# A change to a kernel

A Trainium2 kernel in Tile. Each change is traced through the code before it is run; then its result is given, and at the end why.

## The inputs

From the reference program:

~~~python
D_MODEL = 1024
BATCH = 1
SEQ = 256
DEPTH = 2
N_A_LAYERS = DEPTH // 2
N_B_LAYERS = DEPTH - N_A_LAYERS
D_FF = 256 * ((8 * D_MODEL // 3 + 255) // 256)
CONV_WIDTH = 3
HEAD_DIM = 64
N_HEADS = D_MODEL // (2 * HEAD_DIM)
Q_BLOCK = 128
EPS = 1e-6
LAMBDA_STD = 0.1
DEPTH_2 = 1
A_HEADS = 4
A_DK = 128
A_DV = 128
A_CHUNK = 64
A_QK_W = A_HEADS * A_DK
A_V_W = A_HEADS * A_DV
B_HEADS = 8
B_KV_GROUPS = 2
B_HPG = B_HEADS // B_KV_GROUPS
B_HEAD_DIM = 64
B_Q_W = B_HEADS * B_HEAD_DIM
B_KV_W = B_KV_GROUPS * B_HEAD_DIM
CMP_LEN = 32
CMP_STRIDE = 16
CMP_HIDDEN = 256
SEL_LEN = 64
SEL_TOPK = 16
WINDOW = 512
FORCE_SCORE = 1e4
NEG = -1e30
ROPE_THETA = 500000.0
ROT_DIM = B_HEAD_DIM // 4
D_FF_2 = 4 * D_MODEL
IN_SIZES = [A_QK_W, A_QK_W, A_V_W, A_V_W,
            B_Q_W, 6 * B_KV_W, 3 * B_HEADS,
            2 * D_MODEL]
N_IN = int(sum(IN_SIZES))
SPLIT_POINTS = [int(v) for v in np.cumsum(IN_SIZES)[:-1]]
_drawn_inputs = setup_inputs
def setup_inputs(seed=0):
    out = dict(first_inputs(seed))
    for name, value in second_inputs(seed + 1).items():
        if name != "x":
            out[name + "_2"] = value
    return out
def setup_inputs(seed=0):
    import zlib
    import numpy as np
    out = dict(_drawn_inputs(seed))
    spreads = {}
    factors = {'g_kv': 3.3,
     'g_subln': 4.71,
     'norm1_g_2': 7.3,
     'lb_param_2': 4.169,
     'hgrn_norm_g_2': 8.0,
     'cmp_pe_k_2': 23.133,
     'cmp_pe_v_2': 50.597,
     'cmp_w1_k_2': 3.743,
     'cmp_w2_k_2': 3.594,
     'norm2_g_2': 16.845,
     'final_g_2': 7.725}
    for name, (base, spread) in spreads.items():
        noise = np.random.default_rng([zlib.crc32(name.encode()), seed]).standard_normal(out[name].shape)
        drawn = base * np.exp(spread * noise) if base else spread * noise
        out[name] = __import__('jax').numpy.asarray(drawn.astype(out[name].dtype))
    for name, factor in factors.items():
        out[name] = (out[name] * factor).astype(out[name].dtype)
    return out
~~~

## The kernel

This version passes the check below. Parts that the changes do not touch are left out, as marked.

~~~python
import math
from contextlib import ExitStack, contextmanager
import numpy as np
import concourse.bass as bass
import concourse.tile as tile
from concourse import mybir
from concourse._compat import with_exitstack
F32 = mybir.dt.float32
F32R = mybir.dt.float32r
BF16 = mybir.dt.bfloat16
I32 = mybir.dt.int32
U8 = mybir.dt.uint8
AF = mybir.ActivationFunctionType
OP = mybir.AluOpType
AX = mybir.AxisListType
P = 128
T = 256
D = 1024
KD = D // P
FT = 22
FT2 = 32
LAG = 8
HB = 13
EPS = 1e-6
NEG = -1e30
LAMBDA_INIT = 0.8 - 0.6 * math.exp(-0.3)
MAGIC = 1.5 * 2.0 ** 23
PI_F = 3.1415925
GELU_C = math.sqrt(2.0 / math.pi)
C_ID, C_NEG, C_TRI, C_UP, C_IND, C_CADD, C_CBIN, C_FREQ, C_HH = 0, 128, 256, 384, 512, 514, 546, 578, 586
C_WC, C_SUB, C_NG, C_PE, C_W2K, C_W2V, C_LAM, C_N = 598, 622, 624, 752, 784, 1040, 1168, 1424
def _two_pi_parts():
    rest, parts = 2.0 * math.pi, []
    for _ in range(3):
        e = 2.0 ** (math.floor(math.log2(rest)) - 7)
        parts.append(math.floor(rest / e) * e)
        rest -= parts[-1]
    return parts + [rest]
TWO_PI_PARTS = _two_pi_parts()
# ... lines 40 to 44 left out
    same = i[:, None] // 64 == i[None, :] // 64
# ... lines 46 to 48 left out
    for tb in range(2):
# ... lines 50 to 58 left out
    def add(n, w=1024, src="w", side=False):
        for _ in range(n // 2):
            chunks.append((src, pos[src], w, side))
            pos[src] += 1
    def ffn(nf, per, nq=2):
        add(4 * nq, side=True)
        add(LAG * per - 4 * nq)
        for f in range(LAG, nf, 2):
            add(2 * per)
            add(2)
        add(LAG)
    ffn(FT, 2, 1)
    add(8, side=True)
# ... lines 72 to 80 left out
    add(4, w=792, src="kv")
    add(4)
    add(4, w=792, src="kv")
# ... lines 84 to 91 left out
    def __init__(self, c, h, l):
        self.c, self.h, self.l = c, h, l
class Stream:
    RAW = 3
    SLOTS = 10
# ... lines 97 to 101 left out
        self.chunks, _ = _plan()
# ... lines 103 to 110 left out
    def load(self, fine=0):
        while self.loaded < (fine or self.n) and self.loaded < self.RAW + self.n_lo // 2:
            c = self.loaded
            src, i, w, _ = self.chunks[c]
            t = self.raw_pool.tile([P, 2, 1024], F32, name=f"raw{c}", tag="raw")
            ap = self.srcs[src][i]
            if fine:
                for k in range(2):
                    self.nc.sync.dma_start(t[:, k, :w], ap[:, k])
            else:
                self.nc.sync.dma_start(t[:, :, :w], ap)
            self.raw[c] = t
            self.loaded += 1
    def views(self, i, part):
        c, s = divmod(i, 2)
        _, _, w, side = self.chunks[c]
        r, d = self.raw[c], self.parts[i][part]
        if not side:
            return r[:, s, :w], d[:, :w]
        return (r[:, :, s * 512:s * 512 + 512].rearrange("p s (k c) -> p s k c", k=4),
                d.rearrange("p (k s c) -> p s k c", k=4, s=2))
    def hi(self):
        i = self.n_hi
        if i >= 2 * self.n or (i >= self.SLOTS and i - self.SLOTS not in self.free):
            return False
        self.load()
        if i // 2 not in self.raw:
            return False
        self.parts[i] = tuple(self.hl_pool.tile([P, 1024], F32R, name=f"{t}{i}", tag=t) for t in ("wh", "wl"))
        r, h = self.views(i, 0)
        self.nc.scalar.activation(h, r, AF.Copy)
        self.n_hi += 1
        return True
    def lo(self):
        i = self.n_lo
        if i >= self.n_hi:
            return False
        r, h = self.views(i, 0)
        _, l = self.views(i, 1)
        self.nc.vector.tensor_tensor(l, r, h.bitcast(F32), op=OP.subtract)
        self.n_lo += 1
        self.load()
        return True
    def pump(self, n=1):
        for _ in range(n):
            self.hi()
            self.lo()
    def take(self, n=1):
        out = []
        for c in range(self.taken, self.taken + n):
            while self.n_lo < 2 * c + 2:
                k = self.n_lo
                self.pump()
                assert self.n_lo > k, c
            (h0, l0), (h1, l1) = self.parts[2 * c], self.parts[2 * c + 1]
            out.append(Chunk(c, (h0, h1), (l0, l1)))
        self.taken += n
        return out
    def done(self, ch, s=None):
        for k in (0, 1) if s is None else (s,):
            self.free.add(2 * ch.c + k)
@with_exitstack
def tile_model(ctx: ExitStack, tc: tile.TileContext, w, wkv, x_in, gains, cst_in, pos_in, lbp, out):
    nc = tc.nc
    pool = ctx.enter_context(tc.tile_pool(name="sb", bufs=1))
    raw_pool = ctx.enter_context(tc.tile_pool(name="raw", bufs=Stream.RAW))
    hl_pool = ctx.enter_context(tc.tile_pool(name="hl", bufs=Stream.SLOTS))
    psum = ctx.enter_context(tc.tile_pool(name="ps", bufs=2, space=bass.MemoryType.PSUM))
    uid = [0]
    def sb(shape, tag, dt=F32, bufs=1):
        uid[0] += 1
        return pool.tile(shape, dt, name=f"{tag}_{uid[0]}", tag=tag, bufs=bufs)
    def ps(tag, n=512):
        uid[0] += 1
        return psum.tile([P, n], F32, name=f"{tag}_{uid[0]}", tag=tag)
    def bcast(src, off, n):
        return bass.AP(tensor=src.tensor, offset=src.offset + off, ap=[[0, P], [1, n]])
    st = Stream(nc, raw_pool, hl_pool, {"w": w, "kv": wkv})
    g0 = sb([1, D], "gain", bufs=2)
    nc.gpsimd.dma_start(g0, gains[0:1, :])
    x = sb([P, 2, D], "x")
    nc.sync.dma_start(x[:, 0], x_in[0:P, :])
    cst = sb([P, C_LAM], "cst")
    nc.scalar.dma_start(cst[:, :P], cst_in[:, :P])
    ident = cst[:, C_ID:C_ID + P]
    ones = sb([1, P], "ct")
    nc.vector.memset(ones, 1.0)
# ... lines 198 to 202 left out
    def gain_load(i):
        g = sb([P, D], "gain", bufs=2)
        nc.sync.dma_start(g, bcast(gains, i * D, D))
        return g
    def rsqrt(ss, n, tag):
        k = ss.shape[-1]
        v = sb([P, k], tag + "v", bufs=2)
        r = sb([P, k], tag + "r", bufs=2)
        nc.vector.tensor_scalar(v, ss, 1.0 / n, EPS, op0=OP.mult, op1=OP.add)
        nc.gpsimd.tensor_tensor(r, v, half[:, :k], op=OP.pow)
        return r
    class Bound:
        def __init__(self, gpost, mul, gpre, kind="xt"):
            self.ids = (gpost, gpre)
            self.mul = mul
            self.kind = kind
            self.g = [None, None]
            self.xn = {}
            self.ss = {}
            self.v = {}
            self.t = {}
            self.r = {}
            self.xt = None
        def pre(self, n):
            return self.g[1][:, n * 512:(n + 1) * 512]
        def prep(self):
            for i in range(2):
                self.prep1(i)
        def prep1(self, i):
            if self.ids[i] is not None and self.g[i] is None:
                self.g[i] = gain_load(self.ids[i])
        def square(self, src, n, key):
            if n == 0:
                self.ss[key] = sb([P, 2], "ss", bufs=2)
            junk = sb([P, 512], "junk", BF16)
            nc.scalar.activation(junk, src, AF.Square, accum_out=self.ss[key][:, n:n + 1])
        def root(self, key, n):
            ss = self.ss[key]
            if n == 0:
                self.v[key] = sb([P, 2], "ssv", bufs=2)
                nc.vector.tensor_scalar(self.v[key][:, 0:1], ss[:, 0:1], 1.0 / D, EPS, op0=OP.mult, op1=OP.add)
                return
            v = self.v[key]
            nc.vector.scalar_tensor_tensor(v[:, 1:2], ss[:, 1:2], 1.0 / D, v[:, 0:1], op0=OP.mult, op1=OP.add)
            self.r[key] = sb([P, 1], "ssr", bufs=2)
            nc.gpsimd.tensor_tensor(self.r[key], v[:, 1:2], half[:, :1], op=OP.pow)
# ... lines 249 to 261 left out
        def c2(self, tb):
            if self.ids[0] is None:
                return
            r = self.r[tb]
            for n in range(2):
                c = slice(n * 512, (n + 1) * 512)
                nc.vector.scalar_tensor_tensor(x[:, tb, c], self.t[tb][:, c], r, x[:, tb, c], op0=OP.mult, op1=OP.add)
                self.square(x[:, tb, c], n, tb)
        def c0(self, tb):
            ss = sb([P, 2], "ss", bufs=2)
            v = sb([P, 2], "ssv", bufs=2)
            junk = sb([P, D], "junk", BF16)
            nc.scalar.activation(junk, x[:, tb], AF.Square, accum_out=ss[:, 0:1])
            nc.vector.tensor_scalar(v[:, 0:1], ss[:, 0:1], 1.0 / D, EPS, op0=OP.mult, op1=OP.add)
            self.r[tb] = sb([P, 1], "ssr", bufs=2)
            nc.gpsimd.tensor_tensor(self.r[tb], v[:, 0:1], half[:, :1], op=OP.pow)
        def gain(self, tb, n):
            c = slice(n * 512, (n + 1) * 512)
            nc.vector.tensor_tensor(self.xn[tb][:, c], x[:, tb, c], self.pre(n), op=OP.mult)
        def scale(self, tb, n):
            c = slice(n * 512, (n + 1) * 512)
            nc.vector.tensor_scalar(self.xn[tb][:, c], self.xn[tb][:, c], self.r[tb], None, op0=OP.mult)
        def c3a(self, tb):
            self.xn[tb] = sb([P, D], "tmp", bufs=2)
            for n in range(2):
                self.gain(tb, n)
                if self.ids[0] is not None:
                    self.root(tb, n)
        def c3b(self, tb):
            self.scale(tb, 0)
            self.scale(tb, 1)
        def c3(self, tb):
            self.c3a(tb)
            self.c3b(tb)
        def fill(self, tb):
            if self.kind is None:
                return
            if tb == 0:
                self.xt = XT(self.kind)
            self.xt.fill(tb, self.xn[tb])
    class XT:
        def __init__(self, kind):
            if kind == "xt":
                self.h = sb([P, KD, T], "xth", F32R)
                self.l = sb([P, KD, T], "xtl", F32R)
                self.tiles = None
            else:
                self.tiles = [(htile(), htile()) for _ in range(KD // 2)]
        def H(self, k, tb=None):
            v = self.h[:, k] if self.tiles is None else self.tiles[k // 2][0][:, k % 2]
            return v if tb is None else v[:, tb * P:(tb + 1) * P]
        def L(self, k, tb=None):
            v = self.l[:, k] if self.tiles is None else self.tiles[k // 2][1][:, k % 2]
            return v if tb is None else v[:, tb * P:(tb + 1) * P]
        def fill(self, tb, xn):
            cs = slice(tb * P, (tb + 1) * P)
            for hf in range(2):
                pt = ps("tr")
                for j in range(4):
                    k = hf * 4 + j
                    nc.tensor.transpose(pt[:, j * P:(j + 1) * P], xn[:, k * P:(k + 1) * P], ident)
                if self.tiles is None:
                    ks = slice(hf * 4, hf * 4 + 4)
                    v = pt.rearrange("p (k t) -> p k t", k=4)
                    nc.scalar.activation(self.h[:, ks, cs], v, AF.Copy)
                    nc.vector.tensor_tensor(self.l[:, ks, cs], v, self.h[:, ks, cs].bitcast(F32), op=OP.subtract)
                else:
                    for j in range(2):
                        h, l = (t[:, :, cs] for t in self.tiles[hf * 2 + j])
                        v = pt[:, j * 2 * P:(j + 1) * 2 * P].rearrange("p (k t) -> p k t", k=2)
                        nc.scalar.activation(h, v, AF.Copy)
                        nc.vector.tensor_tensor(l, v, h.bitcast(F32), op=OP.subtract)
    def mm(o, a, b, start, stop):
        nc.tensor.matmul(o, lhsT=a, rhs=b, start=start, stop=stop)
    def ws_piece(o, ch, s, xt, ks=range(KD)):
        ks = list(ks)
        wh, wl = ch.h[s], ch.l[s]
        for i, k in enumerate(ks):
            c = slice(k * P, (k + 1) * P)
            mm(o, wh[:, c], xt.H(k), i == 0, False)
            mm(o, wh[:, c], xt.L(k), False, False)
            mm(o, wl[:, c], xt.H(k), False, i == len(ks) - 1)
    def xs_mm(o, ah, al, bh, bl, start, stop):
        mm(o, ah, bh, start, False)
        mm(o, al, bh, False, False)
        mm(o, ah, bl, False, stop)
    def row(acc, tb, n, h, ch, s, start, stop):
        t = slice(tb * P, (tb + 1) * P)
        c = slice(n * 512, (n + 1) * 512)
        xs_mm(acc(tb, n), h[0][:, t], h[1][:, t], ch.h[s][:, c], ch.l[s][:, c], start, stop)
    def new_acc():
        t = [ps("acc", D).rearrange("p (t c) -> p t c", t=2) for _ in range(2)]
        return lambda tb, n: t[n][:, tb]
    last = {}
    def split(dst, src):
        last["act"] = nc.scalar.activation(dst[:, 0], src, AF.Copy).ins
        last["dve"] = nc.vector.tensor_tensor(dst[:, 1], src, dst[:, 0].bitcast(F32), op=OP.subtract).ins
    class Order:
        def __init__(self):
            self.at = 0
            self.prev = {}
        def mark(self, keep):
            traced = nc.cur_bb.bb.instructions
            for i in traced[self.at:]:
                if i.engine not in (nc.tensor.engine, nc.scalar.engine, nc.vector.engine, nc.gpsimd.engine):
                    continue
                if keep and i.engine in self.prev:
                    tc.add_manual_dep(
                        i, self.prev[i.engine],
                        mybir.DependencyInfo(mybir.DependencyClass.NoSync, mybir.DependencyReason.DATA),
                        reason="ordered")
                self.prev[i.engine] = i.name
            self.at = len(traced)
    order = Order()
    @contextmanager
    def ordered():
        order.mark(False)
        yield
        order.mark(True)
    def later(f):
        with tc.issue_after(last["act"]), tc.issue_after(last["dve"]):
            f()
    def htile():
        return sb([P, 2, T], "h", F32R, bufs=HB)
    def stage_ab(bd, evac, nq=2):
        xt = bd.xt
        chunks = st.take(2 * nq)
        with ordered():
            for tb in range(2):
                for q in range(nq):
                    o = ps("mm")
# ... lines 393 to 408 left out
    def silu_tok(stg):
        def f(q, tb, o):
            v = o.rearrange("p (f s t) -> p f s t", f=2, s=2)
            h = sb([P, 2, P], "h", F32, bufs=HB)
            ev = sb([P, D], "ev", bufs=2)
            s_ = ev[:, :T].rearrange("p (f t) -> p f t", f=2)
            nc.scalar.activation(s_, v[:, :, 0], AF.Silu)
            nc.vector.tensor_tensor(h, s_, v[:, :, 1], op=OP.mult)
            stg[q, tb] = h
        return f
    def relu_tok(stg):
        def f(q, tb, o):
            h = sb([P, 4, P], "h", F32, bufs=HB)
            ev = sb([P, D], "ev", bufs=2)
            nc.scalar.activation(ev[:, :512], o, AF.Relu)
            nc.vector.scalar_tensor_tensor(h.rearrange("p f t -> p (f t)"), o, 0.0, ev[:, :512], op0=OP.max, op1=OP.mult)
            stg[q, tb] = h
        return f
    def copy_tok(stg):
        def f(q, tb, o):
            h = sb([P, 4, P], "h", F32, bufs=HB)
            nc.scalar.activation(h.rearrange("p f t -> p (f t)"), o, AF.Copy)
            stg[q, tb] = h
        return f
    def ab_T(stg, per_q, f0, n=2):
        o = ps("tr").rearrange("p (s t) -> p s t", s=2)
        for i in range(n):
            q, j = divmod(f0 + i, per_q)
            for tb in range(2):
                nc.tensor.transpose(o[:, i, tb * P:(tb + 1) * P], stg[q, tb][:, j], ident)
        return o
    def ffn_evac(o):
        ev = sb([P, 4, T], "ev", bufs=2)
        s, hf = ev[:, 0], ev[:, 1]
        nc.scalar.activation(s, o[:, 0], AF.Silu)
        nc.vector.tensor_tensor(hf, s, o[:, 1], op=OP.mult)
        h = htile()
        split(h, hf)
        return h[:, 0], h[:, 1]
    def relu_evac(o):
        o = o[:, 0]
        ev = sb([P, 4, T], "ev", bufs=2)
        s, hf = ev[:, 0], ev[:, 1]
        nc.scalar.activation(s, o, AF.Relu)
        nc.vector.scalar_tensor_tensor(hf, o, 0.0, s, op0=OP.max, op1=OP.mult)
        h = htile()
        split(h, hf)
        return h[:, 0], h[:, 1]
    class Tail:
        def __init__(self, hs, chunks, acc, first, bd):
            self.hs, self.chunks, self.acc, self.first, self.bd = hs, chunks, acc, first, bd
            self.n = len(hs)
        def row(self, tb, i):
            last = i == self.n - 1
            for n in range(2):
                row(self.acc, tb, n, self.hs[i], self.chunks[i // 2], i % 2, self.first and i == 0, last)
                if last:
                    self.bd.c1(tb, self.acc(tb, n), n)
            if tb:
                st.done(self.chunks[i // 2], i % 2)
        def lead(self):
            with ordered():
                for i in range(self.n - 1):
                    self.row(0, i)
                    st.pump()
        def close(self, at=None, ahead=0):
            bd, n = self.bd, self.n
            at = n - 1 if at is None else at
            with ordered():
                for i in range(at, n):
                    self.row(0, i)
                rows = list(range(ahead, n - 1))
                for i in rows[:2]:
                    self.row(1, i)
                st.hi()
                bd.c2(0)
                bd.c3a(0)
                st.hi()
                st.lo()
                bd.c3b(0)
                for i in rows[2:4]:
                    self.row(1, i)
                    st.hi()
                    st.lo()
                for i in rows[4:]:
                    self.row(1, i)
                    st.hi()
                st.lo()
                bd.fill(0)
                self.row(1, n - 1)
                st.hi()
                st.lo()
                bd.c2(1)
                bd.c3a(1)
                st.lo()
                bd.c3b(1)
                while st.lo():
                    pass
    def tail(hs, chunks, acc, first, bd):
        t = Tail(hs, chunks, acc, first, bd)
        t.lead()
        t.close()
    def ffn(bd, nf, per, out_bd, hooks, nq=2):
        stg = {}
        stage_ab(bd, (silu_tok if per == 2 else relu_tok)(stg), nq)
        xt = bd.xt
        evac = ffn_evac if per == 2 else relu_evac
        acc = new_acc()
        na = 4 * nq // per
        pq = 4 // per
        hs = [None] * nf
        late = list(range(0, na, 2))
        def ab_pair(f0):
            o = ab_T(stg, pq, f0)
            for i in range(2):
                h = htile()
                split(h, o[:, i])
                hs[f0 + i] = (h[:, 0], h[:, 1])
        pend = []
        for f in range(na, nf):
            with ordered():
                o = ps("mm").rearrange("p (s t) -> p s t", s=2)
                for g in range(per):
# ... lines 532 to 534 left out
                    ch, s = pend.pop(0)
                    ws_piece(o[:, g], ch, s, xt)
                    st.pump()
                    st.done(ch, s)
# ... lines 539 to 556 left out
        tail(hs[nf - LAG:], st.take(LAG // 2), acc, False, out_bd)
    def conv(bd, out_bd):
        stg = {}
        stage_ab(bd, copy_tok(stg))
        xt = bd.xt
        got = {}
        def get(p):
            n = q = p // 2
            if q not in got:
                if n < 4:
                    got[n] = ab_T(stg, 4, 2 * n)
                else:
                    o = got[n] = ps("mm").rearrange("p (s t) -> p s t", s=2)
# ... lines 570 to 574 left out
                    if n == 4:
                        nc.scalar.activation(u2, o[:, 0], AF.Copy)
            return u2 if p == 8 else got[q][:, p % 2]
        u2 = sb([P, T], "u2")
        zs = [None] * KD
# ... lines 580 to 597 left out
        acc = new_acc()
        tail(zs, st.take(4), acc, True, out_bd)
    def section(o, xt, tb, chunks, n, at=None):
        for k in range(KD):
            if at and k in at:
                at[k]()
            ch = chunks[k // 4]
            c = slice((k % 2) * n, (k % 2 + 1) * n)
            s = (k // 2) % 2
            xs_mm(o[:, :n], xt.H(k, tb), xt.L(k, tb), ch.h[s][:, c], ch.l[s][:, c], k == 0, k == KD - 1)
    def finish(chunks, n=2):
        for ch in chunks:
            st.done(ch)
            st.pump(n)
    b0 = Bound(None, 1.0, None)
    st.load(1)
    nc.sync.dma_start(x[:, 1], x_in[P:, :])
    st.load()
    g0b = [ps("acc", D)[:, :512] for _ in range(2)]
    for n in range(2):
        mm(g0b[n], ones, g0[:, n * 512:(n + 1) * 512], True, True)
    b0.pre = lambda n: g0b[n]
    with ordered():
        b0.c0(0)
        b0.c3(0)
        st.pump(1)
        st.pump(1)
        b0.c0(1)
        b0.fill(0)
        b0.c3(1)
        st.pump(2)
    def small_constants():
# ... lines 630 to 638 left out
        nc.vector.tensor_tensor(lam_p, lam_v[:, :, 0], lam_v[:, :, 1], op=OP.mult)
        nc.vector.tensor_reduce(lam_s, lam_p, axis=AX.X, op=OP.add)
        lam_e = sb([P, 2], "lame")
        nc.scalar.activation(lam_e, lam_s, AF.Exp)
        nc.vector.tensor_tensor(neglam, lam_e[:, 1:2], lam_e[:, 0:1], op=OP.subtract)
        nc.vector.tensor_scalar(neglam, neglam, -LAMBDA_INIT, None, op0=OP.add)
# ... lines 645 to 649 left out
        for tb in range(2):
# ... lines 651 to 667 left out
    negm = cst[:, C_NEG:C_NEG + P]
# ... lines 669 to 677 left out
    def kv_gain():
        kvb.prep1(1)
    def kv_pre():
        with ordered():
            for tb in range(2):
                kvb.c0(tb)
                kvb.c3(tb)
    def kv_fill():
        for tb in range(2):
            kvb.fill(tb)
# ... lines 688 to 691 left out
    def v_part(s, tb):
        if tb == 0:
            vch[s] = st.take(2)
        o = ps("mm")
        section(o, kvt, tb, vch[s], 512)
        nc.scalar.activation(v[:, tb, s * 512:(s + 1) * 512], o, AF.Copy)
        if tb:
            finish(vch[s])
# ... lines 700 to 705 left out
    def att_kq(h):
        ch = st.take()[0]
        o = ps("mm").rearrange("p (s t) -> p s t", s=2)
        ws_piece(o[:, 0], ch, 0, kvt)
        st.pump(1)
        ws_piece(o[:, 1], ch, 1, qx)
        st.done(ch)
        kq = sb([P, 2, T], "opair", bufs=2)
        nc.scalar.activation(kq[:, 0], o[:, 0], AF.Copy)
        nc.scalar.activation(kq[:, 1], o[:, 1], AF.Copy, scale=0.125)
        st.pump(1)
        return kq
    def att_scores(h, kq):
        sc = ps("acc", D).rearrange("p (c k) -> p c k", c=2)
        for c in range(2):
            r = slice(c * 64, c * 64 + 64)
            mm(sc[:, c, 0:256], kq[r, 1, P:], kq[r, 0], True, True)
            mm(sc[:, c, 256:384], kq[r, 1, :P], kq[r, 0, :P], True, True)
        return sc
    def att_soft(h, sc):
        ev = sb([P, D], "ev", bufs=2)
        dg = sc[:, :, 128:384].rearrange("p c (a k) -> p c a k", a=2)
        nc.vector.tensor_tensor(dg, dg, negm[:, None, None, :].to_broadcast([P, 2, 2, P]), op=OP.add)
        nm = sb([P, 4], "nm", bufs=2)
        p = ev[:, :768].rearrange("p (c k) -> p c k", c=2)
        sm = sb([P, 4], "sm", bufs=2)
        spans = (slice(0, 256), slice(256, 384))
        for i, sp in enumerate(spans):
            nc.vector.tensor_reduce(nm[:, 2 * i:2 * i + 2], sc[:, :, sp], axis=AX.X, op=OP.max, negate=True)
        for i, sp in enumerate(spans):
            for c in range(2):
                q = 2 * i + c
                nc.scalar.activation(p[:, c, sp], sc[:, c, sp], AF.Exp, bias=nm[:, q:q + 1], accum_out=sm[:, q:q + 1])
        r = sb([P, 4], "smr", bufs=2)
        nc.vector.reciprocal(r, sm)
        rl = sb([P, 4], "rl", bufs=2)
        nc.vector.tensor_scalar(rl, r, neglam, None, op0=OP.mult)
        at = sb([P, D], "tmp", bufs=2)
        for i, sp in enumerate(spans):
            nc.vector.tensor_scalar(p[:, 1, sp], p[:, 1, sp], rl[:, 2 * i + 1:2 * i + 2], None, op0=OP.mult)
            nc.vector.scalar_tensor_tensor(at[:, sp], p[:, 0, sp], r[:, 2 * i:2 * i + 1], p[:, 1, sp],
                                           op0=OP.mult, op1=OP.add)
        return at
    def att_T(h):
        pt = ps("tr")
        a = aa[h]
        for j in range(3):
            nc.tensor.transpose(pt[:, j * P:(j + 1) * P], a[:, j * P:(j + 1) * P], ident)
        nc.scalar.activation(a[:, 384:768], pt[:, :384], AF.Copy)
    def att_av(h):
        aT = aa[h][:, 384:768]
        o = ps("tr")
        hc = slice(h * P, (h + 1) * P)
        mm(o[:, 0:P], aT[:, 256:], v[:, 0, hc], True, True)
        mm(o[:, P:2 * P], aT[:, 0:P], v[:, 0, hc], True, False)
        mm(o[:, P:2 * P], aT[:, P:2 * P], v[:, 1, hc], False, True)
        i = h % 2 * 2
        ss = sb([P, 2], "oss", bufs=2)
        junk = sb([P, T], "junk", BF16)
        for b in range(2):
            c = slice(b * P, (b + 1) * P)
            nc.scalar.activation(junk[:, c], o[:, c], AF.Square, accum_out=ss[:, b:b + 1])
        r = rsqrt(ss, P, "ro")
        nc.vector.tensor_tensor(opairs[h // 2][:, i:i + 2], o[:, :T].rearrange("p (a b) -> p a b", a=2),
                                r[:, :, None].to_broadcast([P, 2, P]), op=OP.mult)
    oxb = {}
    def att_out(pr):
        hh, ll = htile(), htile()
        oxb[pr] = (hh, ll)
        op = opairs[pr]
        pt = ps("tr")
        for j in range(4):
            nc.tensor.transpose(pt[:, j * P:(j + 1) * P], op[:, j], ident)
        vv = pt.rearrange("p (h t) -> p h t", h=2)
        nc.scalar.activation(hh, vv, AF.Copy, scale=gsub_s)
        nc.vector.scalar_tensor_tensor(ll, vv, gsub_s, hh.bitcast(F32), op0=OP.mult, op1=OP.subtract)
    b5 = Bound(9, 1.0, 10)
    aa = {}
    for h in range(8):
        if h in (5, 6):
            v_part(1, h - 5)
        kq = att_kq(h)
        if h == 7:
            att_out(0)
            att_out(1)
            b5.prep()
        if h >= 2:
            att_T(h - 2)
        sc = att_scores(h, kq)
        if h >= 2:
            att_av(h - 2)
        aa[h] = att_soft(h, sc)
    acc0 = [ps("mm") for _ in range(2)]
    acc1 = []
    def acc(tb, n):
        if tb and not acc1:
            acc1.extend(ps("acc", D)[:, :512] for _ in range(2))
        return (acc0, acc1)[tb][n]
    wo = Tail([None] * KD, st.take(4), acc, True, b5)
    def outs(pr):
        for k in (2 * pr, 2 * pr + 1):
            wo.hs[k] = tuple(t[:, k % 2] for t in oxb[pr])
    outs(0)
    outs(1)
    with ordered():
        wo.row(0, 0)
        wo.row(0, 1)
        att_T(6)
        wo.row(0, 2)
        att_av(6)
        wo.row(0, 3)
        att_T(7)
        wo.row(1, 0)
        st.pump()
        att_av(7)
        att_out(2)
        outs(2)
        wo.row(1, 1)
        wo.row(0, 4)
        att_out(3)
        outs(3)
        wo.row(0, 5)
        st.pump()
    wo.close(at=6, ahead=2)
    b6 = Bound(11, 0.5, 13)
    ffn(b5, FT, 2, b6, {14: b6.prep})
# ... lines 832 to 834 left out
    hd = bq[:, :, :1280].rearrange("p t (h d) -> p t h d", d=64)
    hv = lambda t: t.rearrange("p (h c) -> p h c", h=4)
    def rope(vw, tb, shape):
        ix = (slice(None), tb) + (None,) * (len(shape) - 2) + (slice(None),)
        c = cos[ix].to_broadcast(shape)
        s = sin[ix].to_broadcast(shape)
        n = len(shape) - 1
        t1 = vw[(slice(None),) * n + (slice(0, 8),)]
# ... lines 843 to 852 left out
    def proj(dst, tb, chs, n, at=None):
        o = ps("mm")
        section(o, xt, tb, chs, n, at)
        nc.scalar.activation(dst, o[:, :n], AF.Copy)
    ch_1 = st.take(2)
    ch_q = st.take(2)
    for tb in range(2):
# ... lines 860 to 866 left out
    for tb in range(2):
# ... lines 868 to 873 left out
    def dup_T(tb, starts):
        du = sb([P, 4, 2, 64], "opair", bufs=2)
        for i, h in enumerate(starts):
            nc.vector.tensor_copy(du[:, 2 * i:2 * i + 2], hd[:, tb, h:h + 2, None, :].to_broadcast([P, 2, 2, 64]))
        pt = ps("tr")
        for j in range(4):
            nc.tensor.transpose(pt[:, j * P:(j + 1) * P], du[:, j].rearrange("p a d -> p (a d)"), ident)
        return hv(pt)
    for tb in range(2):
        cs = slice(tb * P, (tb + 1) * P)
        nc.scalar.activation(cT[:, :, cs], dup_T(tb, (8, 10)), AF.Copy)
    for tb in range(2):
# ... lines 886 to 894 left out
    for tb in range(2):
# ... lines 896 to 915 left out
    for tb in range(2):
# ... lines 917 to 924 left out
    CM = 66
    def cmp_hidden(s):
        o = ps("mm")
# ... lines 928 to 947 left out
    def cmp_gelu():
        nc.vector.tensor_tensor(gl[1], gl[0], gl[0], op=OP.mult)
        nc.vector.tensor_scalar(gl[1], gl[1], 0.044715, 1.0, op0=OP.mult, op1=OP.add)
        nc.vector.tensor_tensor(gl[1], gl[1], gl[0], op=OP.mult)
        nc.scalar.activation(gl[2], gl[1], AF.Tanh, scale=GELU_C)
        nc.vector.tensor_scalar(gl[2], gl[2], 0.5, 0.5, op0=OP.mult, op1=OP.add)
        nc.vector.tensor_tensor(gl[0], gl[0], gl[2], op=OP.mult)
        ge = gl[0].rearrange("p (s m g n) -> p s m g n", s=2, m=2, g=2)
        nc.gpsimd.memset(gpad, 0.0)
        for hh in range(4):
            nc.vector.tensor_copy(gpad[:, :, :, hh, 0:15], ge[:, 1])
# ... lines 959 to 980 left out
    def cmp_scores(tb, g):
# ... lines 982 to 990 left out
        mx = sb([P, 4], "pcm")
        nc.vector.tensor_tensor(t_, ov, ca[:, None, :].to_broadcast([P, 4, 15]), op=OP.add)
        nc.vector.tensor_reduce(mx, t_, axis=AX.X, op=OP.max)
        nc.vector.tensor_tensor(t_, t_, mx[:, :, None].to_broadcast([P, 4, 15]), op=OP.subtract)
        nc.scalar.activation(t_, t_, AF.Exp)
        nc.vector.tensor_tensor(pc[:, :, :15], t_, cb[:, None, :].to_broadcast([P, 4, 15]), op=OP.mult)
        nc.vector.tensor_reduce(ssum[:, tb, 4 * g:4 * g + 4, 0], pc[:, :, :15], axis=AX.X, op=OP.add)
    def cmp_T(tb, g):
        pt = ps("tr")
        nc.tensor.transpose(pt[:, :P], pcs[(2 * tb + g) % 2].rearrange("p h c -> p (h c)"), ident)
        t_ = sb([P, P], "pcT", bufs=2)
        nc.scalar.activation(t_, pt[:, :P], AF.Copy)
        pcT[tb, g] = t_
    def weight(co, tb, h, n, b0_, b1_):
        nc.vector.tensor_scalar(co, ssum[:, tb, h:h + n, b0_:b1_], 1e-30, None, op0=OP.max)
        nc.vector.reciprocal(co, co)
        gv = gates[:, tb].rearrange("p (h b) -> p h b", b=3)[:, h:h + n, b0_:b1_]
        nc.vector.tensor_tensor(co, co, gv, op=OP.mult)
    def cmp_av(tb, g):
        o = ps("tr")
        mm(o[:, :T], pcT[tb, g], vc[:, g], True, True)
        co = sb([P, 4, 1], "coc", bufs=2)
        weight(co, tb, 4 * g, 4, 0, 1)
        t_ = sb([P, 4, 64], "ct", bufs=1)
        nc.vector.tensor_tensor(t_, o[:, :T].rearrange("p (h d) -> p h d", h=4), co.to_broadcast([P, 4, 64]), op=OP.mult)
        y = yb[tb][:, T * g:T * g + T].rearrange("p (h d) -> p h d", h=4)
        nc.vector.tensor_tensor(y, y, t_, op=OP.add)
    pp, pT, avp = {}, {}, {}
    def nsa_scores(i):
        tb, h = divmod(i, 8)
        g = h // 4
        nk = (tb + 1) * P
        r = slice((h % 2) * 64, (h % 2) * 64 + 64)
        cs = slice(tb * P, (tb + 1) * P)
        sc = ps("acc", D).rearrange("p (b c) -> p b c", b=2)
        for b_ in range(2):
            mm(sc[:, b_, :nk], qkT(h // 2)[r, cs], qkT(4 + 2 * b_ + g)[r, :nk], True, True)
        return sc
    def nsa_soft(i, sc):
        tb, h = divmod(i, 8)
        nk = (tb + 1) * P
        dg = sc[:, :, nk - P:nk]
        nc.vector.tensor_tensor(dg, dg, negm[:, None, :].to_broadcast([P, 2, P]), op=OP.add)
        nm = sb([P, 2], "nnm", bufs=2)
        nc.vector.tensor_reduce(nm, sc[:, :, :nk], axis=AX.X, op=OP.max, negate=True)
        p = sb([P, 2, T], "h", bufs=HB)
        for b_ in range(2):
            nc.scalar.activation(p[:, b_, :nk], sc[:, b_, :nk], AF.Exp, bias=nm[:, b_:b_ + 1],
                                 accum_out=ssum[:, tb, h, 1 + b_:2 + b_])
        pp[i] = p
    def nsa_T(i):
        tb, h = divmod(i, 8)
        nb = tb + 1
        pt = ps("tr")
        for b_ in range(2):
            for kb in range(nb):
                j = b_ * nb + kb
                nc.tensor.transpose(pt[:, j * P:(j + 1) * P], pp[i][:, b_, kb * P:(kb + 1) * P], ident)
        t_ = sb([P, 512], "h", bufs=HB)
        nc.scalar.activation(t_[:, :2 * nb * P], pt[:, :2 * nb * P], AF.Copy)
        pT[i] = t_
    def nsa_av(i):
        tb, h = divmod(i, 8)
# ... lines 1054 to 1075 left out
        def part(tb, dst=dst, box=box):
            if tb == 0:
                box["c"] = st.take(2)
            proj(dst[:, tb], tb, box["c"], 512)
            if tb:
                finish(box["c"])
            else:
                st.pump(2)
        fill += [lambda part=part: part(0), lambda part=part: part(1)]
    at_ = {}
    def at(i, f, *a):
        at_.setdefault(i, []).append((f, a))
# ... lines 1088 to 1092 left out
        tb, g = divmod(n, 2)
# ... lines 1094 to 1111 left out
    mgs = []
    def mg_piece():
        if len(mgs) == KD:
            return
        o = ps("mm").rearrange("p (s t) -> p s t", s=2)
# ... lines 1117 to 1123 left out
        nc.scalar.activation(g_, o, AF.Copy)
        mgs.append(g_)
    hw = sb([P, 2, 1304], "big").rearrange("p a b -> p (a b)")
    kk = hw[:, 0:1024].rearrange("p (t c) -> p t c", t=2)
# ... lines 1128 to 1130 left out
    mx = sb([P, 512], "junk")
    nc.vector.tensor_tensor(mx, lbt[:, 0], lbt[:, 1], op=OP.max)
    nc.vector.tensor_tensor(lbt, lbt, mx[:, None, :].to_broadcast([P, 2, 512]), op=OP.subtract)
    nc.scalar.activation(lbt, lbt, AF.Exp)
    mx = sb([P, 512], "junk")
    nc.vector.tensor_tensor(mx, lbt[:, 0], lbt[:, 1], op=OP.add)
# ... lines 1137 to 1140 left out
    for tb in range(2):
# ... lines 1142 to 1149 left out
    ss_ = sb([P, 2, 4, P], "ev", bufs=2)
    S = [ss_[:, 0], ss_[:, 1]]
    dec = sb([P, 2, 4, 2], "dec")
    tri = cst[:, C_TRI:C_TRI + P]
    up = cst[:, C_UP:C_UP + P]
    ind = cst[:, C_IND:C_IND + 2]
    kvp = {}
    def hg_sums(tb):
        o = ps("tr")
        mm(o, tri, af[:, tb], True, True)
        o2 = ps("tr")
        mm(o2, up, af[:, tb], True, True)
        od = ps("acc", D)
        for h in range(4):
            mm(od[:, 2 * h:2 * h + 2], af[:, tb, h * P:(h + 1) * P], ind, True, True)
        nc.scalar.activation(eb, o, AF.Exp)
        nc.scalar.activation(enb, o, AF.Exp, scale=-1.0)
        nc.scalar.activation(erem, o2, AF.Exp)
        nc.scalar.activation(dec[:, tb], od[:, :8].rearrange("p (h c) -> p h c", h=4), AF.Exp)
        nc.vector.tensor_tensor(aq[:, tb], aq[:, tb], eb, op=OP.mult)
        nc.vector.tensor_tensor(enb, kk[:, tb], enb, op=OP.mult)
        nc.vector.tensor_tensor(kk[:, tb], kk[:, tb], erem, op=OP.mult)
    def hg_T(tb):
        for src, dst in ((aq[:, tb], qdT), (enb, kdT)):
            pt = ps("tr")
            for h in range(4):
                nc.tensor.transpose(pt[:, h * P:(h + 1) * P], src[:, h * P:(h + 1) * P], ident)
            nc.scalar.activation(dst, hv(pt), AF.Copy)
            if dst is qdT:
                nc.scalar.activation(qz[:, :, 0, 0:64], hv(pt)[:, :, 0:64], AF.Copy)
                nc.scalar.activation(qz[:, :, 1, 64:], hv(pt)[:, :, 64:], AF.Copy)
    def hg_attn(tb):
        o = hv(ps("tr"))
        for h in range(4):
            mm(o[:, h], kdT[:, h], qdT[:, h], True, True)
        nc.vector.copy_predicated(am, trim, o)
        for c in range(2 - tb):
            o = hv(ps("acc", D)[:, :512])
            r = slice(c * 64, c * 64 + 64)
            for h in range(4):
                mm(o[:, h], kk[r, tb, h * P:(h + 1) * P], av_[r, tb, h * P:(h + 1) * P], True, True)
            kvp[2 * tb + c] = o
    def hg_state(n_):
        sn = S[(n_ + 1) % 2]
        if n_ == 0:
            nc.scalar.activation(sn, kvp[0], AF.Copy)
        else:
            tb, c = divmod(n_, 2)
            for h in range(4):
                nc.vector.scalar_tensor_tensor(sn[:, h], S[n_ % 2][:, h], dec[:, tb, h, c:c + 1], kvp[n_][:, h],
                                               op0=OP.mult, op1=OP.add)
    def hg_out(tb):
        oo = hv(ps("tr"))
        for h in range(4):
            mm(oo[:, h], am[:, h], av_[:, tb, h * P:(h + 1) * P], True, False)
            if tb:
                mm(oo[:, h], qz[:, h, 0], S[0][:, h], False, False)
            mm(oo[:, h], qz[:, h, 1], S[1][:, h], False, True)
        sq = sb([P, 4, P], "junk")
        nc.scalar.activation(sq, oo, AF.Square)
        ssq = sb([P, 4], "hss", bufs=2)
        nc.vector.tensor_reduce(ssq, sq, axis=AX.X, op=OP.add)
        r_ = rsqrt(ssq, P, "rh")
        nc.vector.tensor_tensor(ot, oo, r_[:, :, None].to_broadcast([P, 4, P]), op=OP.mult)
        nc.vector.tensor_tensor(ag[:, tb], ot.rearrange("p h c -> p (h c)"), ag[:, tb], op=OP.mult)
    hg_sums(0)
# ... lines 1216 to 1219 left out
    for tb in range(2):
        gv = hv(ag[:, tb])
        nc.gpsimd.tensor_tensor(gv, gv, ngb[:, None, :].to_broadcast([P, 4, P]), op=OP.mult)
    mg_piece()
    hg_attn(0)
# ... lines 1225 to 1233 left out
    hg_out(1)
    class YX:
        def __init__(self, h, l, off):
            self.h, self.l, self.off = h, l, off
        def H(self, k):
            return self.h[:, k - self.off]
        def L(self, k):
            return self.l[:, k - self.off]
    def y_T(th, tl, tb, src):
        cs = slice(tb * P, (tb + 1) * P)
        pt = ps("tr")
        for j in range(4):
            nc.tensor.transpose(pt[:, j * P:(j + 1) * P], src[:, j * P:(j + 1) * P], ident)
        vv = hv(pt)
        nc.scalar.activation(th[:, :, cs], vv, AF.Copy)
        nc.vector.tensor_tensor(tl[:, :, cs], vv, th[:, :, cs].bitcast(F32), op=OP.subtract)
    yb_h, yb_l = (sb([P, 4, T], "tmp", F32R, bufs=2) for _ in range(2))
    for tb in range(2):
        y_T(yb_h, yb_l, tb, yb[tb])
    while len(mgs) < KD:
        mg_piece()
    for g_ in mgs:
        nc.scalar.activation(g_, g_, AF.Sigmoid)
    brs = st.take(4)
    ya_h, ya_l = sb([P, KD, T], "xth", F32R)[:, :4], sb([P, KD, T], "xtl", F32R)[:, :4]
    ob = [ps("acc", D).rearrange("p (m t) -> p m t", m=4) for _ in range(2)]
    for m in range(KD):
        ws_piece(ob[m // 4][:, m % 4], brs[m // 2], m % 2, YX(yb_h, yb_l, 4), range(4, 8))
        nc.vector.tensor_tensor(mgs[m][:, 1], mgs[m][:, 1], ob[m // 4][:, m % 4], op=OP.mult)
    ms = []
    for m in range(KD):
        o = ps("mm")[:, :T]
        if m == 0:
            for tb in range(2):
                y_T(ya_h, ya_l, tb, ag[:, tb])
        ws_piece(o, brs[m // 2], m % 2, YX(ya_h, ya_l, 0), range(0, 4))
        if m % 2:
            st.done(brs[m // 2])
            st.pump(2)
        ev = sb([P, 4, T], "ev", bufs=2)
        nc.vector.tensor_tensor(ev[:, 0], mgs[m][:, 0], o, op=OP.mult)
        nc.vector.tensor_tensor(ev[:, 2], ev[:, 0], mgs[m][:, 1], op=OP.add)
        h = htile()
        split(h, ev[:, 2])
        ms.append((h[:, 0], h[:, 1]))
    b7.prep()
    acc = new_acc()
    tail(ms, st.take(4), acc, True, b7)
    class Final(Bound):
        def c1(self, tb, acc, n):
            Bound.c1(self, tb, acc, n)
            if n == 0:
                self.t[tb] = sb([P, D], "tmp", bufs=2)
                nc.vector.tensor_tensor(self.t[tb][:, :512], x[:, tb, :512], self.pre(0), op=OP.mult)
        def c3a(self, tb):
            pass
        def c3b(self, tb):
            o, r = self.t[tb], self.r[tb]
            nc.scalar.activation(o[:, :512], o[:, :512], AF.Copy, scale=r)
            nc.vector.scalar_tensor_tensor(o[:, 512:], x[:, tb, 512:], r, self.pre(1), op0=OP.mult, op1=OP.mult)
            nc.scalar.dma_start(out[0, tb * P:(tb + 1) * P, :512], o[:, :512])
            nc.sync.dma_start(out[0, tb * P:(tb + 1) * P, 512:], o[:, 512:])
    b8 = Final(None, 1.0, 15, None)
    ffn(b7, FT2, 1, b8, {20: b8.prep})
_OUT = ((1, T, D), "float32")
def _pack(v):
    f = np.float32
    _, nchunks = _plan()
    w = np.empty((nchunks, P, 2, 1024), f)
    pos = 0
    def put(a):
        nonlocal pos
        w[pos // 2:(pos + len(a)) // 2] = a.reshape(-1, 2, P, 1024).transpose(0, 2, 1, 3)
        pos += len(a)
    def cols(a):
        k, n = a.shape
        return a.reshape(k // P, P, n // P, P).transpose(2, 1, 0, 3).reshape(n // P, P, k)
    def rows(a):
        return a.reshape(a.shape[0] // P, P, a.shape[1])
    def sect(a):
        n = a.shape[1]
        return a.reshape(4, 2, P, n).transpose(0, 2, 1, 3).reshape(4, P, 2 * n)
    def ffn(ups, down):
        nf = ups[0].shape[1] // P
        u = np.stack([cols(a) for a in ups], 1)
        dn = rows(down)
        put(u[:LAG].reshape(-1, P, 1024))
        for i in range(LAG, nf, 2):
            put(u[i:i + 2].reshape(-1, P, 1024))
            put(dn[i - LAG:i - LAG + 2])
        put(dn[nf - LAG:])
    def glu(l, j):
        ffn([v["w_ffn_gate"][l, j], v["w_ffn_up"][l, j]], v["w_ffn_down"][l, j])
# ... lines 1327 to 1334 left out
    kq = np.stack([cols(kv[:, :1024]), cols(v["w_q"][0])], 1).reshape(16, P, 1024)
# ... lines 1336 to 1358 left out
    def const(at, a):
        cst[:, at:at + a.shape[-1]] = a
# ... lines 1361 to 1381 left out
def kernel(**inputs):
# ... lines 1383 to 1387 left out
    for name, a in arrays.items():
        feeds[f"in_{name}_dram"] = a
        args.append(nc.dram_tensor(f"in_{name}_dram", a.shape, mybir.dt.from_np(a.dtype), kind="ExternalInput").ap())
    args.append(nc.dram_tensor("out_0_dram", _OUT[0], mybir.dt.from_np(np.dtype(_OUT[1])), kind="ExternalOutput").ap())
# ... lines 1392 to 1396 left out
~~~

## The check

Each version is built for the chip and then run in the instruction-level simulator with its race detector on. The run must end, and the outputs must be finite and agree with the reference within bounds. A version can fail by a data race, a semaphore race, a deadlock, NaN or inf, wrong values, a read of memory that it has not written, or a refusal by the build. The simulator fills memory that was never written with NaN and refuses most reads of bytes that still belong to an earlier tile. Tile gives a tile its slot at its first write; tiles of one tag take their slots in the order in which the code first writes them, while other ready work may be reordered; a deadlock over slots is found when the kernel is built.

## Change 1, to the kernel above

~~~diff
--- before.py
+++ after.py
@@ -180,9 +180,9 @@
     def sb(shape, tag, dt=F32, bufs=1):
         uid[0] += 1
         return pool.tile(shape, dt, name=f"{tag}_{uid[0]}", tag=tag, bufs=bufs)
-    def ps(tag, n=512):
+    def ps(tag):
         uid[0] += 1
-        return psum.tile([P, n], F32, name=f"{tag}_{uid[0]}", tag=tag)
+        return psum.tile([P, 512], F32, name=f"{tag}_{uid[0]}", tag=tag, bufs=4 if tag == "acc" else 2)
     def bcast(src, off, n):
         return bass.AP(tensor=src.tensor, offset=src.offset + off, ap=[[0, P], [1, n]])
     st = Stream(nc, raw_pool, hl_pool, {"w": w, "kv": wkv})
@@ -350,8 +350,8 @@
         c = slice(n * 512, (n + 1) * 512)
         xs_mm(acc(tb, n), h[0][:, t], h[1][:, t], ch.h[s][:, c], ch.l[s][:, c], start, stop)
     def new_acc():
-        t = [ps("acc", D).rearrange("p (t c) -> p t c", t=2) for _ in range(2)]
-        return lambda tb, n: t[n][:, tb]
+        t = [ps("acc") for _ in range(4)]
+        return lambda tb, n: t[2 * tb + n]
     last = {}
     def split(dst, src):
         last["act"] = nc.scalar.activation(dst[:, 0], src, AF.Copy).ins
@@ -474,33 +474,30 @@
         def close(self, at=None, ahead=0):
             bd, n = self.bd, self.n
             at = n - 1 if at is None else at
+            rows = list(range(ahead, n))
             with ordered():
                 for i in range(at, n):
                     self.row(0, i)
-                rows = list(range(ahead, n - 1))
-                for i in rows[:2]:
-                    self.row(1, i)
+                self.row(1, rows[0])
                 st.hi()
                 bd.c2(0)
                 bd.c3a(0)
-                st.hi()
+                bd.c3b(0)
+                for i in rows[1:5]:
+                    self.row(1, i)
+                    if i < rows[4]:
+                        st.hi()
                 st.lo()
-                bd.c3b(0)
-                for i in rows[2:4]:
-                    self.row(1, i)
-                    st.hi()
-                    st.lo()
-                for i in rows[4:]:
-                    self.row(1, i)
-                    st.hi()
                 st.lo()
                 bd.fill(0)
+                for i in rows[5:-1]:
+                    st.hi()
+                    self.row(1, i)
+                st.lo()
+                st.lo()
                 self.row(1, n - 1)
-                st.hi()
-                st.lo()
                 bd.c2(1)
                 bd.c3a(1)
-                st.lo()
                 bd.c3b(1)
                 while st.lo():
                     pass
@@ -613,7 +610,7 @@
     st.load(1)
     nc.sync.dma_start(x[:, 1], x_in[P:, :])
     st.load()
-    g0b = [ps("acc", D)[:, :512] for _ in range(2)]
+    g0b = [ps("acc") for _ in range(2)]
     for n in range(2):
         mm(g0b[n], ones, g0[:, n * 512:(n + 1) * 512], True, True)
     b0.pre = lambda n: g0b[n]
@@ -716,26 +713,29 @@
         st.pump(1)
         return kq
     def att_scores(h, kq):
-        sc = ps("acc", D).rearrange("p (c k) -> p c k", c=2)
-        for c in range(2):
-            r = slice(c * 64, c * 64 + 64)
-            mm(sc[:, c, 0:256], kq[r, 1, P:], kq[r, 0], True, True)
-            mm(sc[:, c, 256:384], kq[r, 1, :P], kq[r, 0, :P], True, True)
+        sc = []
+        for qs, ks in ((slice(P, T), slice(0, T)), (slice(0, P), slice(0, P))):
+            o = ps("acc")[:, :2 * ks.stop].rearrange("p (c k) -> p c k", c=2)
+            for c in range(2):
+                r = slice(c * 64, c * 64 + 64)
+                mm(o[:, c], kq[r, 1, qs], kq[r, 0, ks], True, True)
+            sc.append(o)
         return sc
     def att_soft(h, sc):
         ev = sb([P, D], "ev", bufs=2)
-        dg = sc[:, :, 128:384].rearrange("p c (a k) -> p c a k", a=2)
-        nc.vector.tensor_tensor(dg, dg, negm[:, None, None, :].to_broadcast([P, 2, 2, P]), op=OP.add)
+        for o in sc:
+            dg = o[:, :, -P:]
+            nc.vector.tensor_tensor(dg, dg, negm[:, None, :].to_broadcast([P, 2, P]), op=OP.add)
         nm = sb([P, 4], "nm", bufs=2)
         p = ev[:, :768].rearrange("p (c k) -> p c k", c=2)
         sm = sb([P, 4], "sm", bufs=2)
         spans = (slice(0, 256), slice(256, 384))
-        for i, sp in enumerate(spans):
-            nc.vector.tensor_reduce(nm[:, 2 * i:2 * i + 2], sc[:, :, sp], axis=AX.X, op=OP.max, negate=True)
+        for i in range(2):
+            nc.vector.tensor_reduce(nm[:, 2 * i:2 * i + 2], sc[i], axis=AX.X, op=OP.max, negate=True)
         for i, sp in enumerate(spans):
             for c in range(2):
                 q = 2 * i + c
-                nc.scalar.activation(p[:, c, sp], sc[:, c, sp], AF.Exp, bias=nm[:, q:q + 1], accum_out=sm[:, q:q + 1])
+                nc.scalar.activation(p[:, c, sp], sc[i][:, c], AF.Exp, bias=nm[:, q:q + 1], accum_out=sm[:, q:q + 1])
         r = sb([P, 4], "smr", bufs=2)
         nc.vector.reciprocal(r, sm)
         rl = sb([P, 4], "rl", bufs=2)
@@ -799,7 +799,7 @@
     acc1 = []
     def acc(tb, n):
         if tb and not acc1:
-            acc1.extend(ps("acc", D)[:, :512] for _ in range(2))
+            acc1.extend(ps("acc") for _ in range(2))
         return (acc0, acc1)[tb][n]
     wo = Tail([None] * KD, st.take(4), acc, True, b5)
     def outs(pr):
@@ -1022,7 +1022,7 @@
         nk = (tb + 1) * P
         r = slice((h % 2) * 64, (h % 2) * 64 + 64)
         cs = slice(tb * P, (tb + 1) * P)
-        sc = ps("acc", D).rearrange("p (b c) -> p b c", b=2)
+        sc = ps("acc").rearrange("p (b c) -> p b c", b=2)
         for b_ in range(2):
             mm(sc[:, b_, :nk], qkT(h // 2)[r, cs], qkT(4 + 2 * b_ + g)[r, :nk], True, True)
         return sc
@@ -1159,7 +1159,7 @@
         mm(o, tri, af[:, tb], True, True)
         o2 = ps("tr")
         mm(o2, up, af[:, tb], True, True)
-        od = ps("acc", D)
+        od = ps("acc")
         for h in range(4):
             mm(od[:, 2 * h:2 * h + 2], af[:, tb, h * P:(h + 1) * P], ind, True, True)
         nc.scalar.activation(eb, o, AF.Exp)
@@ -1184,7 +1184,7 @@
             mm(o[:, h], kdT[:, h], qdT[:, h], True, True)
         nc.vector.copy_predicated(am, trim, o)
         for c in range(2 - tb):
-            o = hv(ps("acc", D)[:, :512])
+            o = hv(ps("acc"))
             r = slice(c * 64, c * 64 + 64)
             for h in range(4):
                 mm(o[:, h], kk[r, tb, h * P:(h + 1) * P], av_[r, tb, h * P:(h + 1) * P], True, True)
@@ -1256,10 +1256,10 @@
         nc.scalar.activation(g_, g_, AF.Sigmoid)
     brs = st.take(4)
     ya_h, ya_l = sb([P, KD, T], "xth", F32R)[:, :4], sb([P, KD, T], "xtl", F32R)[:, :4]
-    ob = [ps("acc", D).rearrange("p (m t) -> p m t", m=4) for _ in range(2)]
+    ob = [ps("acc").rearrange("p (m t) -> p m t", m=2) for _ in range(4)]
     for m in range(KD):
-        ws_piece(ob[m // 4][:, m % 4], brs[m // 2], m % 2, YX(yb_h, yb_l, 4), range(4, 8))
-        nc.vector.tensor_tensor(mgs[m][:, 1], mgs[m][:, 1], ob[m // 4][:, m % 4], op=OP.mult)
+        ws_piece(ob[m // 2][:, m % 2], brs[m // 2], m % 2, YX(yb_h, yb_l, 4), range(4, 8))
+        nc.vector.tensor_tensor(mgs[m][:, 1], mgs[m][:, 1], ob[m // 2][:, m % 2], op=OP.mult)
     ms = []
     for m in range(KD):
         o = ps("mm")[:, :T]
~~~

### Trace

1. Hunks in order.
- `ps`: every PSUM tile becomes [P, 512] fp32, one bank; tag "acc" gets `bufs=4`, "mm" and "tr" keep 2.
- `new_acc`: four one-bank "acc" tiles indexed `2 * tb + n`, in place of two two-bank tiles indexed `t[n][:, tb]`.
- `Tail.close`: reorders `row(1, i)`, `st.hi`, `st.lo`, `bd.c3b(0)`, `bd.fill(0)`; touches tags "wh", "wl", "raw", "tmp", "tr".
- `g0b`: two one-bank "acc" tiles.
- `att_scores`: two one-bank "acc" tiles, one per query block, with `c` = 0 and 1 as column halves.
- `att_soft`: reads `sc[i]` instead of `sc[:, :, sp]`.
- `acc1`: two one-bank "acc" tiles.
- `nsa_scores`: `sc` is one bank, `b` halves of 256 columns.
- `hg_sums`: `od` is one bank.
- `hg_attn`: the `kvp` tiles are one bank each.
- `ob`: four tiles with two 256-column halves each.

2. PSUM space. Before: "acc" 2 × 2 banks, "mm" 2, "tr" 2, total 8. After: 4 × 1 + 2 + 2 = 8 banks. Does a left-out caller still pass `ps(tag, D)`? Such a call would raise at build; cmp_scores, cmp_out, nsa_av, conv and ffn are partly left out, and every printed call has been converted.

3. `new_acc`. Before, `t[n][:, tb]` was 512 columns, a whole bank. Now `t[2*tb+n]` is also a whole bank: (0,0)→t0, (0,1)→t1, (1,0)→t2, (1,1)→t3. Each `row` opens its group with `start` in a private bank, so no `first_mm` clears another group's bits. All four "acc" slots are live together, holding the same four banks as before. In `tail`, `lead` writes t0, t1 and `close` writes t2, t3, in the order the code writes them.

4. `close`, row coverage. For `tail`: n = 8, ahead = 0, `rows` = 0..7. `row(1,0)`, then `rows[1:5]` = 1..4, `rows[5:-1]` = 5, 6, then `row(1,7)`. Each row once, `start` at i = 0 when `first`, `last` at 7. For `wo.close(at=6, ahead=2)`: `rows` = 2..7; row 2, then 3..6, `rows[5:-1]` empty, then 7. Rows (1,0) and (1,1) were issued earlier. `rows[4]` = 6 exists. Coverage is complete in both cases.

5. `close`, stream slots. `hi` refuses unless `i - self.SLOTS` is in `self.free`, and `st.done` in `row` adds to `free` only after the tb = 1 matmuls are traced. So a new "wh" tile never needs a slot whose readers come later in the code. With n = 8: one `hi` after row 0, three after rows 1..3, two `lo`, `fill(0)`, two `hi` before rows 5 and 6, two `lo`, then `while st.lo()` drains the rest. A "wl" slot for part i is freed by the same rows as its "wh" slot, which precede the `lo`. `load` stays bounded by `self.RAW + self.n_lo // 2`. Fewer `hi` calls are made up by the pump loop in `take`. Moving `c3b(0)` up keeps it after `c3a(0)`, which in `Bound` writes `self.xn[0]` and, where `ids[0]` is not None, the root. No cycle appears in these lines.

6. `att_scores`, indices. First pass: `qs` = 128:256, `ks` = 0:256, `o` = [P, 2, 256], columns 0:256 for c = 0 and 256:512 for c = 1. Second pass: `qs` = 0:128, `ks` = 0:128, `o` = [P, 2, 128], columns 0:128 and 128:256. These match the old `sc[:, c, 0:256]` and `sc[:, c, 256:384]`. Each matmul has start and stop set, and a second `first_mm` clears bits, not data, so c = 0's result survives.

7. `att_soft`, values. The old mask covered columns 128:384 as two 128 blocks: keys 128:256 of the second query block and the whole first block. `o[:, :, -P:]` picks exactly those. `nm[:, 2i + c]`, `sm[:, q]` and `p[:, c, sp]` line up with `sc[i][:, c]`: widths 256 and 128. Every column read was written by a matmul. The arithmetic is unchanged.

8. `att_scores`, row tiles and banks. `r = slice(c * 64, c * 64 + 64)` slices both operands `kq[r, 1, qs]` and `kq[r, 0, ks]`. c = 0 reads partitions 0:64 and c = 1 reads partitions 64:128, so K = 64 and the two matmuls sit in different row tiles of the array. Before, `sc[:, c]` of a [P, 1024] tile put c = 0 in the first bank and c = 1 in the second, and the two matmuls sharing a bank shared `r`. Now `o[:, 0]` and `o[:, 1]` are halves of one bank. Both write 128 output partitions, so all four quadrants.

9. Does anything order the pair? At h = 0 the loop issues `mm(o[:, 0], kq[0:64, ...])` and then `mm(o[:, 1], kq[64:128, ...])`, adjacent on TensorE. The columns are disjoint, so there is no data dependency, and both read the two copies into `kq`. Tile gives two TensorE instructions queue order only, which does not cover different row tiles. The Trainium skill, TensorE: Matmul & The Clock Gate, says matmuls start and end in program order, but those in distinct row groups run concurrently, a few nanoseconds apart. The Trainium skill, PSUM — Partial Sum Buffer, says different row tiles must not access one bank at once, that software has to synchronise them, and that two such writes of one tiling mode into one bank and quadrant raise the collision error at 4 or more fp32 columns per matmul. Here 256 columns stream per matmul. This is an unordered PSUM bank conflict, present on every head and in both tiles.

10. `nsa_scores`. Both `b_` matmuls use the same `r`, fixed by `h % 2`, so they share one row tile and queue order holds in the shared bank. `nk` = 128 or 256 fits the 256-column half. Head i + 1 uses the other row tile but a new tile in another bank, with a slot freed only after its readers.

11. `hg_attn` and `hg_sums`. Each `c` takes its own `ps("acc")`, and the four `h` matmuls in it share `r`. `kvp[0..2]` plus `od` need at most four slots against four available. `od` uses columns 0:8.

12. `ob`. m = 0 → `ob[0][:, 0]`, m = 3 → `ob[1][:, 1]`, m = 7 → `ob[3][:, 1]`. Before, two pieces also shared each bank. The group for m ends before m + 1 opens, K is 128 throughout, and the VectorE read against the next matmul in that bank is a two-engine pair that Tile serialises. `g0b` and `acc1` keep one bank per group.

13. Weighing. Space, values, coverage and stream slots close in steps 2 to 7 and 10 to 12, with the left-out callers of `ps` as a small unknown. The pair of row-tile matmuls into one bank in `att_scores` has nothing between them on any schedule and is first met at h = 0. The forecast is a failure by PSUM bank conflict, reported as a data race.

Verdict before the run: it fails with a data race (chance of passing: 10 in 100).

### Result

The version failed with a data race.

~~~text
PsumBankConflict: PSUM bank conflict (core 0): PE WRITE(acc_462_7234) and the earlier PE WRITE(acc_462_7234) both use PSUM bank 2, partitions 0-31, and nothing orders them: the earlier instruction is PE instruction #4885 and engine PE is only synchronized with PE instructions through #4870. PSUM collision: two Tensor Engine matmuls from different row tiles (stationary operands at SBUF partitions 0 and 64, tiling mode 64x128) write the same PSUM bank quadrant (partitions 0-127 and 0-127) without ordering. The PE array runs different row tiles of one tiling mode concurrently; on trn2 this is NRT error 1004 (PSUM_COLLISION) at 4 or more fp32 columns per matmul and silently wrong sums at 1-2 columns.
Prior Instruction I-7235 :  PE Matmult wait:S[Activation_49]>=479 out=[dt.float32@acc_462_7234_set:[[512, 128], [1, 256]]] in=[dt.float32@opair_461_7225_set:[[512, 64], [1, 256]], dt.float32@opair_461_7225_set+384:[[512, 64], [1, 128]]] start_tensor_calc=True stop_tensor_calc=True tile_size=(64, 128) tile_position=(0, 0) 
Current Instruction I-7236 :  PE Matmult out=[dt.float32@acc_462_7234_set+256:[[512, 128], [1, 256]]] in=[dt.float32@opair_461_7225_set+32768:[[512, 64], [1, 256]], dt.float32@opair_461_7225_set+33152:[[512, 64], [1, 128]]] start_tensor_calc=True stop_tensor_calc=True tile_size=(64, 128) tile_position=(64, 0)  update:S[PE_49]+=16
~~~

## Trying a fix

Steps 8 and 9 found this fault. `acc_462_7234` is the 512-column `o` for `qs` = P:T; I-7235 (`c` = 0, SBUF partition 0) and I-7236 (`c` = 1, partition 64, `+256`) fill its halves in PSUM bank 2. Each bank must receive only one `r`, so tiles should follow `c`.

~~~diff
--- before.py
+++ after.py
@@ -715,9 +715,9 @@
     def att_scores(h, kq):
         sc = []
-        for qs, ks in ((slice(P, T), slice(0, T)), (slice(0, P), slice(0, P))):
-            o = ps("acc")[:, :2 * ks.stop].rearrange("p (c k) -> p c k", c=2)
-            for c in range(2):
-                r = slice(c * 64, c * 64 + 64)
-                mm(o[:, c], kq[r, 1, qs], kq[r, 0, ks], True, True)
+        for c in range(2):
+            r = slice(c * 64, c * 64 + 64)
+            o = ps("acc")
+            mm(o[:, 0:256], kq[r, 1, P:], kq[r, 0], True, True)
+            mm(o[:, 256:384], kq[r, 1, :P], kq[r, 0, :P], True, True)
             sc.append(o)
         return sc
@@ -725,5 +725,5 @@
         ev = sb([P, D], "ev", bufs=2)
         for o in sc:
-            dg = o[:, :, -P:]
+            dg = o[:, 128:384].rearrange("p (a k) -> p a k", a=2)
             nc.vector.tensor_tensor(dg, dg, negm[:, None, :].to_broadcast([P, 2, P]), op=OP.add)
         nm = sb([P, 4], "nm", bufs=2)
@@ -731,10 +731,12 @@
         sm = sb([P, 4], "sm", bufs=2)
         spans = (slice(0, 256), slice(256, 384))
-        for i in range(2):
-            nc.vector.tensor_reduce(nm[:, 2 * i:2 * i + 2], sc[i], axis=AX.X, op=OP.max, negate=True)
         for i, sp in enumerate(spans):
             for c in range(2):
                 q = 2 * i + c
-                nc.scalar.activation(p[:, c, sp], sc[i][:, c], AF.Exp, bias=nm[:, q:q + 1], accum_out=sm[:, q:q + 1])
+                nc.vector.tensor_reduce(nm[:, q:q + 1], sc[c][:, None, sp], axis=AX.X, op=OP.max, negate=True)
+        for i, sp in enumerate(spans):
+            for c in range(2):
+                q = 2 * i + c
+                nc.scalar.activation(p[:, c, sp], sc[c][:, sp], AF.Exp, bias=nm[:, q:q + 1], accum_out=sm[:, q:q + 1])
         r = sb([P, 4], "smr", bufs=2)
         nc.vector.reciprocal(r, sm)
~~~

Both matmuls into a one-bank tile now share `r`, so queue order suffices, and `c` = 0 and 1 use different banks. Each head still takes two "acc" tiles, each using 384 of 512 columns. Masks, maxima and exponentials keep their columns and `q` indices. The new risks are the singleton dimension in `tensor_reduce` and a later fault hidden by this early stop, perhaps in the left-out lines; a pass is likely. Chance of passing: 87 in 100.

The patched version passed the check.

The pass confirms that the conflict is gone and the result holds; the patched version was not run on a chip. The patch cures the fault and adds no order between row tiles. It gives up the tiles per query block, and four `tensor_reduce` calls replace two. "Each bank must receive only one `r`" is too strong: matmuls with different `r` may use one bank if something orders them.

## Why change 1 failed

The rule comes from the Trainium skill, PSUM — Partial Sum Buffer: matmuls from different row tiles must not access one bank at the same time, and software must order them. In the original kernel `sc` spanned two banks and `sc[:, c]` stepped 512 fp32, so each row tile had its own bank.

A chip would be harmed: by the skill page and the message, 4 or more columns raise error 1004, and these write 256 (not run on a chip).

The trace in hindsight. Steps 8 and 9 decided it, by the real cause.

One slip in step 9: "256 columns stream per matmul" holds for the first tile; the second, with `ks` = 0:128, streams 128, still above the threshold of 4.

Step 13's "first met at h = 0" is likely, but the message names no head. Step 2 rested on left-out callers of `ps`; the kernel built and ran, so that doubt is settled. The patched version differs in `att_scores` and `att_soft` alone, so the reordered `close`, `nsa_scores` and `ob` clear the check together with the rest of the change; no run tested them alone.

Step 3's order, `lead` writing t0 and t1 and `close` writing t2 and t3, describes first writes only where `first` is True. `ffn` calls `tail` with `first` False, so its four groups must open earlier, in left-out lines, and `close` also writes the last row of t0 and t1. This did not bear on the verdict. The trace named no second fault.

To carry over. When a change repacks PSUM outputs into fewer banks, list for each bank the operand start partitions of the matmuls that write it. Matmuls from different row tiles of one tiling mode, such as operands sliced at partitions 0 and 64, must not write one bank and quadrant without an explicit ordering, even when their columns are disjoint.
